# A change to a kernel

A Trainium2 kernel in Tile. Each change is traced through the code before it is run; then its result is given, and at the end why.

## The inputs

From the reference program:

~~~python
D_MODEL = 1024
BATCH = 1
SEQ = 512
DEPTH = 1
LRU_WIDTH = 1024
LRU_BLOCKS = 16
LRU_BLOCK_W = LRU_WIDTH // LRU_BLOCKS
CONV_WIDTH = 4
LRU_C = 8.0
HEAD_DIM = 64
N_Q_HEADS = 16
N_KV_HEADS = 4
Q_PER_KV = N_Q_HEADS // N_KV_HEADS
ATTN_WIDTH = N_Q_HEADS * HEAD_DIM
KV_WIDTH = N_KV_HEADS * HEAD_DIM
WINDOW = 128
BLOCK = 128
ROPE_THETA = 10000.0
D_FF = 2816
MACARON_SCALE = 0.5
NORM_EPS = 1e-6
MASK_VALUE = -1e30
IN_WIDTH = 2 * LRU_WIDTH + ATTN_WIDTH + 2 * KV_WIDTH + 2 * D_MODEL
IN_SPLITS = (
    LRU_WIDTH,
    2 * LRU_WIDTH,
    2 * LRU_WIDTH + ATTN_WIDTH,
    2 * LRU_WIDTH + ATTN_WIDTH + KV_WIDTH,
    2 * LRU_WIDTH + ATTN_WIDTH + 2 * KV_WIDTH,
    2 * LRU_WIDTH + ATTN_WIDTH + 2 * KV_WIDTH + D_MODEL,
)
kernel_name = "hybrid_rglru_swa_sink_macaron_block"
_drawn_inputs = setup_inputs
def setup_inputs(seed: int = 0) -> dict:
    key = jax.random.key(seed)
    ks = jax.random.split(key, 24)
    def nrm(k, shape, scale):
        return jax.random.normal(k, shape, jnp.float32) * scale
    def gain(k, shape):
        return 1.0 + 0.05 * jax.random.normal(k, shape, jnp.float32)
    u = jax.random.uniform(ks[13], (DEPTH, LRU_WIDTH), jnp.float32, minval=0.9, maxval=0.999)
    a0 = u ** (1.0 / LRU_C)
    lam = jnp.log(a0) - jnp.log1p(-a0)
    return {
        "x": nrm(ks[0], (BATCH, SEQ, D_MODEL), 1.0),
        "ffn1_pre_g": gain(ks[1], (DEPTH, D_MODEL)),
        "ffn1_w_gu": nrm(ks[2], (DEPTH, D_MODEL, 2 * D_FF), D_MODEL ** -0.5),
        "ffn1_w_down": nrm(ks[3], (DEPTH, D_FF, D_MODEL), D_FF ** -0.5),
        "ffn1_post_g": gain(ks[4], (DEPTH, D_MODEL)),
        "mix_pre_g": gain(ks[5], (DEPTH, D_MODEL)),
        "w_in": nrm(ks[6], (DEPTH, D_MODEL, IN_WIDTH), D_MODEL ** -0.5),
        "conv_w": nrm(ks[7], (DEPTH, CONV_WIDTH, LRU_WIDTH), CONV_WIDTH ** -0.5),
        "conv_b": nrm(ks[8], (DEPTH, LRU_WIDTH), 0.01),
        "lru_w_a": nrm(ks[9], (DEPTH, LRU_BLOCKS, LRU_BLOCK_W, LRU_BLOCK_W), LRU_BLOCK_W ** -0.5),
        "lru_b_a": nrm(ks[10], (DEPTH, LRU_WIDTH), 0.01),
        "lru_w_x": nrm(ks[11], (DEPTH, LRU_BLOCKS, LRU_BLOCK_W, LRU_BLOCK_W), LRU_BLOCK_W ** -0.5),
        "lru_b_x": nrm(ks[12], (DEPTH, LRU_WIDTH), 0.01),
        "lru_lambda": lam,
        "attn_sinks": nrm(ks[14], (DEPTH, N_Q_HEADS), 0.5),
        "w_proj_lru": nrm(ks[15], (DEPTH, LRU_WIDTH, D_MODEL), LRU_WIDTH ** -0.5),
        "w_proj_attn": nrm(ks[16], (DEPTH, ATTN_WIDTH, D_MODEL), ATTN_WIDTH ** -0.5),
        "w_out": nrm(ks[17], (DEPTH, D_MODEL, D_MODEL), D_MODEL ** -0.5),
        "mix_post_g": gain(ks[18], (DEPTH, D_MODEL)),
        "ffn2_pre_g": gain(ks[19], (DEPTH, D_MODEL)),
        "ffn2_w_gu": nrm(ks[20], (DEPTH, D_MODEL, 2 * D_FF), D_MODEL ** -0.5),
        "ffn2_w_down": nrm(ks[21], (DEPTH, D_FF, D_MODEL), D_FF ** -0.5),
        "ffn2_post_g": gain(ks[22], (DEPTH, D_MODEL)),
    }
def setup_inputs(seed=0):
    import zlib
    import numpy as np
    out = dict(_drawn_inputs(seed))
    spreads = {}
    factors = {'lru_b_a': 32.715, 'lru_b_x': 22.541, 'attn_sinks': 4.726, 'ffn2_post_g': 3.575}
    for name, (base, spread) in spreads.items():
        noise = np.random.default_rng([zlib.crc32(name.encode()), seed]).standard_normal(out[name].shape)
        drawn = base * np.exp(spread * noise) if base else spread * noise
        out[name] = __import__('jax').numpy.asarray(drawn.astype(out[name].dtype))
    for name, factor in factors.items():
        out[name] = (out[name] * factor).astype(out[name].dtype)
    return out
~~~

## The kernel

This version passes the check below.

~~~python
from contextlib import ExitStack
import concourse.bass as bass
import concourse.tile as tile
from concourse import mybir
from concourse.masks import make_identity
from concourse._compat import with_exitstack
F32 = mybir.dt.float32
F32R = mybir.dt.float32r
AF = mybir.ActivationFunctionType
ALU = mybir.AluOpType
AX = mybir.AxisListType
PSUM = bass.MemoryType.PSUM
DRAM = bass.MemoryType.DRAM
P = 128
Y0, Y1 = 2, 2
W0, W1 = 3, 2
TA = (6, 6, 5)
TF = {"b1": (3, 3, 3, 3), "b2": (3, 3, 3, 4)}
AT0, AT1 = (2, 3, 4, 5, 6, 7), (0, 1)
T = 512
NT = T // P
D = 1024
KD = D // P
FF = 2816
KF = FF // P
EPS = 1e-6
NH = 16
NKV = 4
HD = 64
SQRT_2_PI = 0.7978845608028654
GELU_C = 0.044715
@with_exitstack
def hybrid_block_kernel(ctx, tc, x, gains, gu1, dn1, w_x, w_gate, w_qkv, w_gl, w_ga, w_pl, w_pa,
                        w_o, gu2, dn2, vecs, bd, sinks, rope, mask, out):
    nc = tc.nc
    V, A, G, PE, SP = nc.vector, nc.scalar, nc.gpsimd, nc.tensor, nc.sync
    const = ctx.enter_context(tc.tile_pool(name="const", bufs=1))
    upool = ctx.enter_context(tc.tile_pool(name="upool", bufs=1))
    big = ctx.enter_context(tc.tile_pool(name="big", bufs=15))
    rawp = ctx.enter_context(tc.tile_pool(name="rawp", bufs=3))
    t4p = ctx.enter_context(tc.tile_pool(name="t4p", bufs=5))
    t2p = ctx.enter_context(tc.tile_pool(name="t2p", bufs=10))
    small = ctx.enter_context(tc.tile_pool(name="small", bufs=8))
    psum = ctx.enter_context(tc.tile_pool(name="psum", bufs=8, space=PSUM))
    dram = ctx.enter_context(tc.tile_pool(name="dram", bufs=1, space=DRAM))
    def bank(name):
        return psum.tile([P, 512], F32, name=name, tag="bank")
    def t4(name, dtype=F32):
        return t4p.tile([P, 1024], dtype, name=name, tag="t4")
    def t2(name, dtype=F32):
        return t2p.tile([P, 512], dtype, name=name, tag="t2")
    def b8(name, shape, dtype=F32):
        return big.tile(shape, dtype, name=name, tag="b8")
    def sm(name, n=1):
        return small.tile([P, n], F32, name=name, tag=f"sm{n}")
    worder = []
    for gu, dn in ((gu1, dn1), (gu2, dn2)):
        worder += [gu[j, i] for j in range(KF) for i in range(2)]
        worder += [dn[c] for c in range(KF)]
        if gu is gu1:
            worder += [w_x[c] for c in range(4)] + [w_qkv[0, i] for i in range(4)]
            worder += [w_x[c] for c in range(4, 8)] + [w_qkv[1, i] for i in range(4)]
            worder += [w_gate[c] for c in range(8)] + [w_qkv[2, i] for i in range(4)]
            worder += [w[c] for c in range(8) for w in (w_gl, w_pl)]
            worder += [w[c] for c in range(8) for w in (w_ga, w_pa)]
            worder += [w_o[c] for c in range(8)]
    AHEAD = 2
    RAHEAD = 3
    raws = []
    wready = []
    wdma = []
    wpos = [0]
    def wload(upto):
        while len(raws) < min(upto, len(worder)):
            n = len(raws)
            raw = rawp.tile([P, 1024], F32, name=f"wraw{n}", tag="wraw")
            wdma.append(SP.dma_start(raw, worder[n]))
            raws.append(raw)
    def wsplit(upto):
        while len(wready) < min(upto, len(worder)):
            n = len(wready)
            w = b8(f"w{n}", [P, 2, 1024], F32R)
            A.copy(w[:, 0, :], raws[n])
            V.tensor_tensor(out=w[:, 1, :], in0=raws[n], in1=w[:, 0, :].bitcast(F32),
                                               op=ALU.subtract)
            wready.append((w[:, 0, :], w[:, 1, :]))
            wload(n + 1 + RAHEAD)
    def wget():
        i = wpos[0]
        wpos[0] += 1
        wsplit(i + 1 + AHEAD)
        return wready[i]
    live = []
    def start(gen):
        n = next(gen, None)
        if n is not None:
            live.append([gen, n])
    def tick():
        for item in list(live):
            item[1] -= 1
            if item[1] <= 0:
                n = next(item[0], None)
                if n is None:
                    live.remove(item)
                else:
                    item[1] = n
    def mm3(o, ah, al, bh, bl, start, stop):
        PE.matmul(o, lhsT=ah, rhs=bh, start=start, stop=False)
        PE.matmul(o, lhsT=ah, rhs=bl, start=False, stop=False)
        PE.matmul(o, lhsT=al, rhs=bh, start=False, stop=stop)
    def gain_pair(i, n, name):
        t = b8(name, [P, 2, D])
        for j in range(n):
            (SP if name == "g_pre1" else A).dma_start(t[:, j, :], gains[i + j].partition_broadcast(P))
        return t[:, 0, :], t[:, 1, :]
    xv = x.rearrange("(t p) d -> t p d", p=P)
    ov = out.rearrange("(t p) d -> t p d", p=P)
    xin = []
    for t in range(NT):
        xt = b8(f"x_{t}", [P, 2, D])
        SP.dma_start(xt[:, 0, :], xv[t])
        xin.append(xt)
        if t == 0:
            g_pre = gain_pair(0, 1, "g_pre1")[0]
        if t >= 1:
            wload(t)
    ident = const.tile([P, P], F32, name="ident")
    make_identity(nc, ident)
    mhalf = const.tile([P, 1], F32, name="mhalf")
    G.memset(mhalf, -0.5)
    def rstd(ms, name):
        r = sm(name)
        G.tensor_tensor(out=r, in0=ms, in1=mhalf, op=ALU.pow)
        return r
    def new_u(name):
        uh = upool.tile([P, KD, T], F32R, name=f"{name}h", tag="uh")
        ul = upool.tile([P, KD, T], F32R, name=f"{name}l", tag="ul")
        return uh, ul
    def normalise(h, un, t, g, name):
        ms = sm(f"{name}ms{t}")
        A.activation(un, h, AF.Square, scale=1.0 / 32.0, accum_out=ms)
        me = sm(f"{name}me{t}")
        V.tensor_scalar_add(me, ms, EPS)
        r = rstd(me, f"{name}r{t}")
        V.scalar_tensor_tensor(out=un, in0=h, scalar=r, in1=g, op0=ALU.mult, op1=ALU.mult)
        return un
    def to_features(un, t, u, name):
        uh, ul = u
        for half in range(2):
            b = bank(f"{name}tp{t}{half}")
            for i in range(4):
                k = 4 * half + i
                PE.transpose(out=b[:, i * P:(i + 1) * P], in_=un[:, k * P:(k + 1) * P], identity=ident)
            bv = b.rearrange("p (k t) -> p k t", k=4)
            sl = (slice(None), slice(4 * half, 4 * half + 4), slice(t * P, (t + 1) * P))
            A.copy(uh[sl], bv)
            V.tensor_tensor(out=ul[sl], in0=bv, in1=uh[sl].bitcast(F32), op=ALU.subtract)
    def post_norm(banks, t, g, rh, scale, name, dst=None):
        ms2 = sm(f"{name}ps{t}", 2)
        res, h = rh[:, 0, :], rh[:, 1, :]
        junk = t4(f"{name}sq{t}")
        cols = (slice(0, 512), slice(512, 1024))
        for i in range(2):
            A.activation(junk[:, cols[i]], banks[i], AF.Square, scale=1.0 / 32.0, accum_out=ms2[:, i:i + 1])
            V.scalar_tensor_tensor(out=h[:, cols[i]], in0=banks[i], scalar=scale, in1=g[:, cols[i]],
                                   op0=ALU.mult, op1=ALU.mult)
        me = sm(f"{name}pe{t}")
        V.tensor_scalar(out=me, in0=ms2[:, 0:1], scalar1=ms2[:, 1:2], scalar2=EPS, op0=ALU.add, op1=ALU.add)
        r = rstd(me, f"{name}pr{t}")
        if dst is None:
            V.scalar_tensor_tensor(out=h, in0=h, scalar=r, in1=res, op0=ALU.mult, op1=ALU.add)
            return h
        for i in range(2):
            V.scalar_tensor_tensor(out=h[:, cols[i]], in0=h[:, cols[i]], scalar=r, in1=res[:, cols[i]],
                                   op0=ALU.mult, op1=ALU.add)
            (SP if i == 0 else A).dma_start(dst[:, cols[i]], h[:, cols[i]])
    def feat_chunk(b, w, u, tok):
        wh, wl = w
        for k in range(KD):
            ks = slice(k * P, (k + 1) * P)
            mm3(b[:, tok], wh[:, ks], wl[:, ks], u[0][:, k, tok], u[1][:, k, tok], k == 0, k == KD - 1)
    ALL = slice(0, T)
    HALVES = (slice(0, T // 2), slice(T // 2, T))
    def first_four(u, name, done):
        first = []
        for i in range(4):
            first.append((wget(), bank(f"{name}{i}")))
        for tok in HALVES:
            for i, (w, b) in enumerate(first):
                feat_chunk(b, w, u, tok)
                tick()
                if tok is HALVES[1]:
                    done(i, b)
    def split_chunk(p, ph, pl, i):
        A.copy(ph[:, i, :], p[:, i, :])
        V.tensor_tensor(out=pl[:, i, :], in0=p[:, i, :], in1=ph[:, i, :].bitcast(F32), op=ALU.subtract)
    def gate_up(u, name):
        ps = []
        sp = []
        def split(c):
            if c % 4 == 0:
                sp.append((b8(f"{name}ph{c // 4}", [P, 4, T], F32R), b8(f"{name}pl{c // 4}", [P, 4, T], F32R)))
            split_chunk(ps[c // 4], *sp[-1], c % 4)
        def chunk(c):
            if c + 2 < KF and c >= 2:
                split(c + 2)
            return sp[c // 4]
        def tail(j, bg, bu):
            if j % 4 == 0:
                ps.append(b8(f"{name}p{j // 4}", [P, 4, T]))
            s = t2(f"{name}s{j}")
            A.activation(s, bg, AF.Tanh, scale=0.5)
            V.scalar_tensor_tensor(out=s, in0=s, scalar=1.0, in1=bg, op0=ALU.add, op1=ALU.mult)
            V.scalar_tensor_tensor(out=ps[-1][:, j % 4, :], in0=s, scalar=0.5, in1=bu, op0=ALU.mult, op1=ALU.mult)
        bs = []
        def done(i, b):
            bs.append(b)
            if i % 2 == 1:
                tail(i // 2, bs[i - 1], b)
        first_four(u, f"{name}f", done)
        for j in range(2, KF):
            bb = []
            for i in range(2):
                w = wget()
                b = bank(f"{name}g{j}{i}")
                feat_chunk(b, w, u, ALL)
                tick()
                bb.append(b)
            tail(j, *bb)
            if j >= KF - 4:
                split(j - KF + 4)
        return chunk
    def token_out(chunk, n, epilogue, name, TAIL):
        banks = {}
        def block(t, c, w, half):
            ph, pl = chunks[c]
            ts_ = slice(t * P, (t + 1) * P)
            if (t, half) not in banks:
                banks[t, half] = bank(f"{name}o{t}{half}")
            ns = slice(half * 512, (half + 1) * 512)
            mm3(banks[t, half], ph[:, c % 4, ts_], pl[:, c % 4, ts_], w[0][:, ns], w[1][:, ns], c == 0, c == n - 1)
        chunks = {}
        tail = []
        for c in range(n):
            w = wget()
            chunks[c] = chunk(c)
            if c < n - TAIL:
                for t in range(NT):
                    for half in range(2):
                        block(t, c, w, half)
                tick()
            else:
                tail.append((c, w))
        for t in range(NT):
            for half in range(2):
                for c, w in tail:
                    block(t, c, w, half)
            start(epilogue(t, (banks[t, 0], banks[t, 1])))
            tick()
    def boundary(src, dst, g_post, g_pre, u, scale, name):
        rhs = []
        def residual():
            t = len(rhs)
            if t < NT:
                rh = b8(f"{name}rh{t}", [P, 2, D])
                A.dma_start(rh[:, 0, :], src[t])
                rhs.append(rh)
        residual()
        residual()
        def epilogue(t, banks):
            residual()
            h = post_norm(banks, t, g_post, rhs[t], scale, f"{name}q", dst[t] if g_pre is None else None)
            if g_pre is None:
                return
            un = normalise(h, t4(f"{name}un{t}"), t, g_pre, f"{name}n")
            A.dma_start(dst[t], h)
            yield TF[name][t]
            to_features(un, t, u, f"{name}n")
        return epilogue
    u1 = new_u("u1")
    def first_norm(t):
        un = normalise(xin[t][:, 0, :], xin[t][:, 1, :], t, g_pre, "n1")
        if t >= 2:
            yield t - 1
        to_features(un, t, u1, "n1")
    for t in range(NT):
        start(first_norm(t))
        if t < 2:
            wsplit(t + 1)
    chunk1 = gate_up(u1, "f1")
    g_post, g_pre = gain_pair(1, 2, "g_b1")
    u2 = new_u("u2")
    hs = [dram.tile([P, D], F32, name=f"h_spill{t}") for t in range(NT)]
    token_out(chunk1, KF, boundary(xv, hs, g_post, g_pre, u2, 0.5, "b1"), "f1", TA[0])
    vec = const.tile([P, 8, KD], F32, name="vec")
    sink = const.tile([P, NH], F32, name="sink")
    cs = const.tile([P, 2, NT, HD // 2], F32, name="cs")
    msk = const.tile([P, 2 * P], F32, name="msk")
    with tc.issue_after(wdma[2 * KF].ins):
        SP.dma_start(vec, vecs)
        SP.dma_start(sink, sinks.partition_broadcast(P))
        SP.dma_start(cs, rope)
        SP.dma_start(msk, mask)
    hb = const.tile([P, 2, KD], F32, name="hb")
    V.tensor_scalar_mul(hb, vec[:, 5:7, :], 0.5)
    lam = vec[:, 7, :]
    sp = const.tile([P, KD], F32, name="sp")
    z = const.tile([P, KD], F32, name="z")
    q2 = const.tile([P, KD], F32, name="q2")
    A.activation(z, lam, AF.Abs)
    A.activation(z, z, AF.Exp, scale=-1.0)
    V.tensor_scalar_add(q2, z, 2.0)
    V.reciprocal(q2, q2)
    V.tensor_tensor(out=z, in0=z, in1=q2, op=ALU.mult)
    V.tensor_tensor(out=q2, in0=z, in1=z, op=ALU.mult)
    V.tensor_scalar_mul(sp, q2, 1.0 / 17.0)
    for d in range(15, 1, -2):
        V.scalar_tensor_tensor(out=sp, in0=sp, scalar=1.0 / d, in1=q2, op0=ALU.add, op1=ALU.mult)
    V.scalar_tensor_tensor(out=sp, in0=sp, scalar=1.0, in1=z, op0=ALU.add, op1=ALU.mult)
    V.tensor_scalar(out=z, in0=lam, scalar1=-1.0, scalar2=0.0, op0=ALU.mult, op1=ALU.max)
    V.scalar_tensor_tensor(out=sp, in0=sp, scalar=2.0, in1=z, op0=ALU.mult, op1=ALU.add)
    nsp = const.tile([P, KD], F32, name="nsp")
    V.tensor_scalar_mul(nsp, sp, -4.0)
    bdt = []
    for i in range(2):
        raw = t4(f"bdraw{i}")
        A.dma_start(raw, bd[i])
        t = b8(f"bd{i}", [P, 2, D], F32R)
        A.copy(t[:, 0, :], raw)
        V.tensor_tensor(out=t[:, 1, :], in0=raw, in1=t[:, 0, :].bitcast(F32), op=ALU.subtract)
        bdt.append(t)
    def lru_chunk(c, b, a4, m4, bx4, last):
        i = c % 4
        xc = t2(f"xc{c}")
        A.activation(xc, b, AF.Identity, scale=vec[:, 3, c:c + 1], bias=vec[:, 4, c:c + 1])
        for s in range(1, 4):
            V.scalar_tensor_tensor(out=xc[:, s:], in0=b[:, :T - s], scalar=vec[:, 3 - s, c:c + 1], in1=xc[:, s:],
                                   op0=ALU.mult, op1=ALU.add)
        xh, xl = t2(f"xch{c}", F32R), t2(f"xcl{c}", F32R)
        A.copy(xh, xc)
        V.tensor_tensor(out=xl, in0=xc, in1=xh.bitcast(F32), op=ALU.subtract)
        yield Y1 if c >= 4 else Y0
        cb = slice(c * P, (c + 1) * P)
        br, bi = bank(f"r{c}"), bank(f"i{c}")
        mm3(br, bdt[0][:, 0, cb], bdt[0][:, 1, cb], xh, xl, True, True)
        mm3(bi, bdt[1][:, 0, cb], bdt[1][:, 1, cb], xh, xl, True, True)
        tr = t2(f"tr{c}")
        A.activation(tr, br, AF.Tanh, scale=0.5, bias=hb[:, 0, c:c + 1])
        ti = bx4[:, i, :]
        A.activation(ti, bi, AF.Tanh, scale=0.5, bias=hb[:, 1, c:c + 1])
        V.scalar_tensor_tensor(out=ti, in0=ti, scalar=1.0, in1=xc, op0=ALU.add, op1=ALU.mult)
        A.activation(a4[:, i, :], tr, AF.Exp, scale=nsp[:, c:c + 1], bias=nsp[:, c:c + 1])
        A.activation(tr, tr, AF.Tanh, scale=nsp[:, c:c + 1], bias=nsp[:, c:c + 1])
        A.activation(m4[:, i, :], a4[:, i, :], AF.Square)
        V.scalar_tensor_tensor(out=m4[:, i, :], in0=m4[:, i, :], scalar=1.0, in1=tr, op0=ALU.add, op1=ALU.mult)
        if not last:
            return
        yield 1
        V.tensor_scalar_min(m4, m4, 0.0)
        A.activation(m4, m4, AF.Sqrt, scale=-0.25)
        for i in range(4):
            yield 1
            V.tensor_tensor(out=bx4[:, i, :], in0=bx4[:, i, :], in1=m4[:, i, :], op=ALU.mult)
            V.tensor_tensor_scan(out=m4[:, i, :], data0=a4[:, i, :], data1=bx4[:, i, :], initial=0.0,
                                 op0=ALU.mult, op1=ALU.add)
    hl = []
    def x_group(gi):
        a4, m4, bx4 = (b8(f"{n}{gi}", [P, 4, T]) for n in ("la", "lm", "lb"))
        hl.append(m4)
        cr = range(4 * gi, 4 * gi + 4)
        if gi == 0:
            first_four(u2, "x", lambda c, b: start(lru_chunk(c, b, a4, m4, bx4, c == cr[-1])))
        else:
            for c in cr:
                w = wget()
                b = bank(f"x{c}")
                feat_chunk(b, w, u2, ALL)
                tick()
                start(lru_chunk(c, b, a4, m4, bx4, c == cr[-1]))
    def qkv_group(gi, unit=lambda i: None):
        bs = [bank(f"qkv{gi}_{t}") for t in range(NT)]
        for kk in range(4):
            wh, wl = wget()
            for t in range(NT):
                for k2 in range(2):
                    k = 2 * kk + k2
                    ns = slice(k2 * 512, (k2 + 1) * 512)
                    ts_ = slice(t * P, (t + 1) * P)
                    mm3(bs[t], u2[0][:, k, ts_], u2[1][:, k, ts_], wh[:, ns], wl[:, ns], k == 0, k == KD - 1)
            tick()
            unit(kk)
        return bs
    def rotate(b, n, t, name):
        zv = b[:, :n * HD].rearrange("p (h e) -> p h e", e=HD // 2)
        sh = [P, 2 * n, HD // 2]
        za, zb = t2(f"{name}a"), t2(f"{name}b")
        av = za[:, :n * HD].rearrange("p (h e) -> p h e", e=HD // 2)
        bv = zb[:, :n * HD].rearrange("p (h e) -> p h e", e=HD // 2)
        V.tensor_tensor(out=av, in0=zv, in1=cs[:, 0, t:t + 1, :].broadcast_to(sh), op=ALU.mult)
        V.tensor_tensor(out=bv, in0=zv, in1=cs[:, 1, t:t + 1, :].broadcast_to(sh), op=ALU.mult)
        a5 = av.rearrange("p (h two) e -> p h two e", two=2)
        b5 = bv.rearrange("p (h two) e -> p h two e", two=2)
        G.tensor_tensor(out=a5[:, :, 0, :], in0=a5[:, :, 0, :], in1=b5[:, :, 1, :], op=ALU.subtract)
        G.tensor_tensor(out=a5[:, :, 1, :], in0=a5[:, :, 1, :], in1=b5[:, :, 0, :], op=ALU.add)
        return za[:, :n * HD].rearrange("p (h e) -> p h e", e=HD)
    def kv_tile(b, t, kp, vt):
        ko = rotate(b, NKV, t, f"ko{t}")
        ks = t4(f"ks{t}", F32R).rearrange("p (s g u e) -> p s g u e", s=2, g=NKV, u=2)
        kb = ko.rearrange("p g (u e) -> p g u e", u=1).broadcast_to([P, NKV, 2, HD])
        A.copy(ks[:, 0], kb)
        V.tensor_tensor(out=ks[:, 1], in0=kb, in1=ks[:, 0].bitcast(F32), op=ALU.subtract)
        vv = b[:, NKV * HD:].rearrange("p (g e) -> p g e", e=HD)
        A.copy(vt[:, t, :, 0, :], vv)
        V.tensor_tensor(out=vt[:, t, :, 1, :], in0=vv, in1=vt[:, t, :, 0, :].bitcast(F32), op=ALU.subtract)
        yield 1 + t
        for s in range(2):
            b = bank(f"kt{t}{s}")
            for g in range(NKV):
                PE.transpose(out=b[:, g * P:(g + 1) * P],
                             in_=ks[:, s, g].rearrange("p u e -> p (u e)").bitcast(F32), identity=ident)
            for i in range(2):
                bv = b[:, 2 * i * P:(2 * i + 2) * P].rearrange("p (g k) -> p g k", g=2)
                if s == 0:
                    A.copy(kp[i][:, s, t], bv)
                else:
                    V.tensor_copy(kp[i][:, s, t], bv)
    def q_tile(b, t, gi, qt):
        qo = rotate(b, 8, t, f"qo{gi}{t}")
        qs = t4(f"qs{gi}{t}", F32R).rearrange("p (h s e) -> p h s e", h=8, s=2)
        A.copy(qs[:, :, 0, :], qo)
        V.tensor_tensor(out=qs[:, :, 1, :], in0=qo, in1=qs[:, :, 0, :].bitcast(F32), op=ALU.subtract)
        yield 1 + t
        for half in range(2):
            b = bank(f"qtp{gi}{t}{half}")
            for i in range(4):
                PE.transpose(out=b[:, i * P:(i + 1) * P],
                             in_=qs[:, 4 * half + i].rearrange("p s e -> p (s e)").bitcast(F32), identity=ident)
            bv = b.rearrange("p (h k) -> p h k", h=4)
            dst = qt[t // 2][:, t % 2, 4 * half:4 * half + 4, :]
            if half == 0:
                A.copy(dst, bv)
            else:
                V.tensor_copy(dst, bv)
    def attend(g, n, qt, kp, vt, y):
        nm = f"at{g}{n}"
        nk = 1 if n == 0 else 2
        W = nk * P
        tiles = slice(n - nk + 1, n + 1)
        s = t4(f"{nm}s")[:, :4 * W].rearrange("p (h w) -> p h w", h=4)
        mk = msk[:, 2 * P - W:].rearrange("p (o w) -> p o w", o=1).broadcast_to([P, 2, W])
        for half in range(2):
            b = bank(f"{nm}b{half}")
            for i in range(2):
                q = qt[n // 2][:, n % 2, (g % 2) * 4 + 2 * half + i, :]
                o = b[:, i * W:(i + 1) * W].rearrange("p (a k) -> p a k", a=nk)
                for sgn in range(2):
                    PE.matmul(o, lhsT=q, rhs=kp[g // 2][:, sgn, tiles, g % 2, :], start=sgn == 0, stop=sgn == 1)
            V.scalar_tensor_tensor(out=s[:, 2 * half:2 * half + 2, :],
                                   in0=b[:, :2 * W].rearrange("p (h w) -> p h w", h=2), scalar=HD ** -0.5, in1=mk,
                                   op0=ALU.mult, op1=ALU.add)
        sk = sink[:, 4 * g:4 * g + 4]
        mx = sm(f"{nm}m", 4)
        V.reduce_max(mx, s, axis=AX.X)
        V.tensor_tensor(out=mx, in0=mx, in1=sk, op=ALU.max)
        es = sm(f"{nm}e", 4)
        V.tensor_tensor(out=es, in0=sk, in1=mx, op=ALU.subtract)
        V.tensor_scalar_mul(mx, mx, -1.0)
        ss = sm(f"{nm}ss", 4)
        for j in range(4):
            A.activation(s[:, j, :], s[:, j, :], AF.Exp, bias=mx[:, j:j + 1], accum_out=ss[:, j:j + 1])
        A.activation(es, es, AF.Exp)
        V.tensor_tensor(out=ss, in0=ss, in1=es, op=ALU.add)
        V.reciprocal(ss, ss)
        G.tensor_tensor(out=s, in0=s, in1=ss.rearrange("p (h o) -> p h o", o=1).broadcast_to([P, 4, W]), op=ALU.mult)
        yield W0
        pt = []
        for kb in range(nk):
            b = bank(f"{nm}t{kb}")
            for j in range(4):
                PE.transpose(out=b[:, j * P:(j + 1) * P], in_=s[:, j, kb * P:(kb + 1) * P], identity=ident)
            ph, pl = t2(f"{nm}ph{kb}", F32R), t2(f"{nm}pl{kb}", F32R)
            A.copy(ph, b)
            V.tensor_tensor(out=pl, in0=b, in1=ph.bitcast(F32), op=ALU.subtract)
            pt.append((ph, pl))
        yield W1
        o = bank(f"{nm}o")
        for kb in range(nk):
            v = vt[:, n - nk + 1 + kb, g].rearrange("p s e -> p (s e)")
            for i in range(2):
                PE.matmul(o, lhsT=v, rhs=pt[kb][i], start=kb + i == 0, stop=kb + i == nk)
        r = g % 2
        own, oth = slice(HD * r, HD * r + HD), slice(HD * (1 - r), HD * (1 - r) + HD)
        tmp = t2(f"{nm}c")
        A.copy(tmp[own, :], o[oth, :])
        V.tensor_tensor(out=y[own, :, n * P:(n + 1) * P], in0=o[own, :].rearrange("p (h q) -> p h q", h=4),
                        in1=tmp[own, :].rearrange("p (h q) -> p h q", h=4), op=ALU.add)
    yl = []
    def gate_chunk(c):
        w = wget()
        b = bank(f"gt{c}")
        feat_chunk(b, w, u2, ALL)
        if c % 4 == 0:
            yl.append((b8(f"ylh{c}", [P, 4, T], F32R), b8(f"yll{c}", [P, 4, T], F32R)))
        p = t2(f"gp{c}")
        A.activation(p, b, AF.Square)
        V.scalar_tensor_tensor(out=p, in0=p, scalar=1.0 / GELU_C, in1=b, op0=ALU.add, op1=ALU.mult)
        A.activation(p, p, AF.Tanh, scale=SQRT_2_PI * GELU_C)
        V.scalar_tensor_tensor(out=p, in0=p, scalar=1.0, in1=b, op0=ALU.add, op1=ALU.mult)
        V.scalar_tensor_tensor(out=p, in0=p, scalar=0.5, in1=hl[c // 4][:, c % 4, :], op0=ALU.mult, op1=ALU.mult)
        yh, yo = yl[-1]
        A.copy(yh[:, c % 4, :], p)
        V.tensor_tensor(out=yo[:, c % 4, :], in0=p, in1=yh[:, c % 4, :].bitcast(F32), op=ALU.subtract)
        tick()
    def sig_gate(c, src, name):
        w = wget()
        b = bank(f"{name}g{c}")
        feat_chunk(b, w, u2, ALL)
        s = t2(f"{name}s{c}")
        A.activation(s, b, AF.Tanh, scale=0.5)
        tick()
        wh, wl = wget()
        b = bank(f"{name}p{c}")
        for k in range(KD):
            ks = slice(k * P, (k + 1) * P)
            sh, sl = src[k // 4]
            mm3(b, wh[:, ks], wl[:, ks], sh[:, k % 4, :], sl[:, k % 4, :], k == 0, k == KD - 1)
        tick()
        return s, b
    x_group(0)
    bs = qkv_group(0)
    kp = [b8(f"kp{i}", [P, 2, NT, 2, P], F32R) for i in range(2)]
    vt = b8("vt", [P, NT, NKV, 2, HD], F32R)
    for t in range(NT):
        start(kv_tile(bs[t], t, kp, vt))
    x_group(1)
    def q_group(gi, unit=lambda i: None):
        bs = qkv_group(1 + gi, unit)
        qt = [b8(f"qt{gi}{i}", [P, 2, 8, P], F32R) for i in range(2)]
        for t in range(NT):
            start(q_tile(bs[t], t, gi, qt))
        return qt
    q0 = q_group(0)
    y0 = b8("ya0", [P, 4, T])
    todo = [(g, n) for n in range(NT) for g in range(2)]
    def next_attend(*a):
        if todo:
            g, n = todo.pop(0)
            start(attend(g, n, q0 if g < 2 else q1, kp, vt, y0 if g < 2 else y1))
    for c in range(KD):
        gate_chunk(c)
        if c in AT0:
            next_attend()
    q1 = q_group(1, lambda i: next_attend() if i in AT1 else None)
    y1 = b8("ya1", [P, 4, T])
    ya = []
    def split_y(src, name):
        d = b8(f"{name}h", [P, 4, T], F32R), b8(f"{name}l", [P, 4, T], F32R)
        ya.append(d)
        for i in range(4):
            split_chunk(src, *d, i)
            yield 1
    m1 = []
    todo += [(g, n) for n in range(NT) for g in range(2, 4)]
    for c in range(KD):
        s, b = sig_gate(c, yl, "gl")
        if c % 4 == 0:
            m1.append(b8(f"m1{c}", [P, 4, T]))
        V.scalar_tensor_tensor(out=m1[-1][:, c % 4, :], in0=s, scalar=1.0, in1=b, op0=ALU.add, op1=ALU.mult)
        if c == 2:
            start(split_y(y0, "ya0"))
        next_attend()
        if c % 2 == 1:
            next_attend()
    while live:
        tick()
    start(split_y(y1, "ya1"))
    while live:
        tick()
    mg = []
    for c in range(KD):
        s, b = sig_gate(c, ya, "ga")
        if c % 4 == 0:
            mg.append((b8(f"mgh{c}", [P, 4, T], F32R), b8(f"mgl{c}", [P, 4, T], F32R)))
        V.scalar_tensor_tensor(out=s, in0=s, scalar=1.0, in1=b, op0=ALU.add, op1=ALU.mult)
        V.tensor_tensor(out=s, in0=s, in1=m1[c // 4][:, c % 4, :], op=ALU.add)
        mh, ml = mg[-1]
        A.mul(mh[:, c % 4, :], s, 0.5)
        V.scalar_tensor_tensor(out=ml[:, c % 4, :], in0=s, scalar=0.5, in1=mh[:, c % 4, :].bitcast(F32),
                               op0=ALU.mult, op1=ALU.subtract)
    g_post, g_pre = gain_pair(3, 2, "g_b2")
    u3 = new_u("u3")
    hs2 = [dram.tile([P, D], F32, name=f"h2_spill{t}") for t in range(NT)]
    token_out(lambda c: mg[c // 4], KD, boundary(hs, hs2, g_post, g_pre, u3, 1.0, "b2"), "wo", TA[1])
    chunk2 = gate_up(u3, "f2")
    g_post, _ = gain_pair(5, 1, "g_b3")
    token_out(chunk2, KF, boundary(hs2, ov, g_post, None, None, 0.5, "b3"), "f2", TA[2])
_VECS = ["conv_b", "lru_b_a", "lru_b_x", "lru_lambda"]
def _layout(inputs):
    import numpy as np
    c = np.ascontiguousarray
    f = {k: np.asarray(v)[0] for k, v in inputs.items()}
    a = {}
    a["x"] = c(f["x"])
    a["gains"] = np.stack([f[n] for n in ("ffn1_pre_g", "ffn1_post_g", "mix_pre_g", "mix_post_g",
                                          "ffn2_pre_g", "ffn2_post_g")])
    def gu(w):
        return c(w.reshape(KD, P, 2, KF, P).transpose(3, 2, 1, 0, 4).reshape(KF, 2, P, D))
    def chunks(w):
        return c(w.reshape(KD, P, KD, P).transpose(2, 1, 0, 3).reshape(KD, P, D))
    a["gu1"], a["dn1"] = gu(f["ffn1_w_gu"]), c(f["ffn1_w_down"].reshape(KF, P, D))
    w = f["w_in"]
    a["w_x"], a["w_gate"] = chunks(w[:, D:2 * D]), chunks(w[:, :D])
    qkv = np.stack([w[:, 3072:3584], w[:, 2048:2560], w[:, 2560:3072]])
    a["w_qkv"] = c(qkv.reshape(3, 4, 2, P, 512).transpose(0, 1, 3, 2, 4).reshape(3, 4, P, 1024))
    a["w_gl"], a["w_ga"] = chunks(w[:, 3584:4608]), chunks(w[:, 4608:])
    a["w_pl"] = chunks(f["w_proj_lru"])
    wa = f["w_proj_attn"].reshape(2, 2, 4, HD, D).transpose(0, 2, 1, 3, 4).reshape(D, D)
    a["w_pa"] = chunks(wa)
    a["w_o"] = c(f["w_out"].reshape(KD, P, D))
    a["gu2"], a["dn2"] = gu(f["ffn2_w_gu"]), c(f["ffn2_w_down"].reshape(KF, P, D))
    vec = [f["conv_w"][i] for i in range(4)] + [f[n] for n in _VECS]
    a["vecs"] = c(np.stack(vec).reshape(8, KD, P).transpose(2, 0, 1))
    bd = np.zeros((2, 2, HD, KD, 2, HD), np.float32)
    wb = np.stack([f["lru_w_a"], f["lru_w_x"]]).reshape(2, KD, 2, HD, HD)
    for r in range(2):
        bd[:, r, :, :, r, :] = wb[:, :, r].transpose(0, 2, 1, 3)
    a["bd"] = bd.reshape(2, P, D)
    a["sinks"] = f["attn_sinks"]
    half = HD // 2
    inv = (10000.0 ** (-np.arange(half) / half)).astype(np.float32)
    ang = np.arange(T, dtype=np.float32)[:, None] * inv[None, :]
    a["rope"] = c(np.stack([np.cos(ang), np.sin(ang)]).astype(np.float32).reshape(2, NT, P, half).transpose(2, 0, 1, 3))
    qi, si = np.arange(P)[:, None], np.arange(2 * P)[None, :]
    a["mask"] = np.where((si > qi) & (si <= qi + P), 0.0, -1e30).astype(np.float32)
    return a
_OUTS = [((1, 512, 1024), "float32")]
def kernel(**inputs):
    import numpy as _np
    import concourse.bacc as _bacc
    import concourse.tile as _tile
    from concourse import mybir as _mybir
    from concourse.bass_utils import run_bass_kernel_spmd as _run
    nc = _bacc.Bacc("TRN2", target_bir_lowering=False, num_devices=1)
    arrays, args = {}, []
    for name, a in _layout(inputs).items():
        arrays[f"in_{name}_dram"] = a
        args.append(nc.dram_tensor(f"in_{name}_dram", a.shape, _mybir.dt.from_np(a.dtype), kind="ExternalInput").ap())
    shape, dtype = _OUTS[0]
    o = nc.dram_tensor("out_0_dram", shape, _mybir.dt.from_np(_np.dtype(dtype)), kind="ExternalOutput").ap()
    args.append(o[0])
    with _tile.TileContext(nc) as tc:
        hybrid_block_kernel(tc, *args)
    r = _run(nc, [arrays], core_ids=[0])
    return r.results[0]["out_0_dram"]
~~~

## The check

Each version is built for the chip and then run in the instruction-level simulator with its race detector on. The run must end, and the outputs must be finite and agree with the reference within bounds. A version can fail by a data race, a semaphore race, a deadlock, NaN or inf, wrong values, a read of memory that it has not written, or a refusal by the build. The simulator fills memory that was never written with NaN and refuses most reads of bytes that still belong to an earlier tile. Tile gives a tile its slot at its first write; tiles of one tag take their slots in the order in which the code first writes them, while other ready work may be reordered; a deadlock over slots is found when the kernel is built.

## Change 1, to the kernel above

~~~diff
--- before.py
+++ after.py
@@ -16,7 +16,7 @@
 W0, W1 = 3, 2
 TA = (6, 6, 5)
 TF = {"b1": (3, 3, 3, 3), "b2": (3, 3, 3, 4)}
-AT0, AT1 = (2, 3, 4, 5, 6, 7), (0, 1)
+AT0, AT1 = (1, 2,  3, 4, 5, 6,7), ()
 T = 512
 NT = T // P
 D = 1024
@@ -82,7 +82,7 @@
             w = b8(f"w{n}", [P, 2, 1024], F32R)
             A.copy(w[:, 0, :], raws[n])
             V.tensor_tensor(out=w[:, 1, :], in0=raws[n], in1=w[:, 0, :].bitcast(F32),
-                                               op=ALU.subtract)
+                            op=ALU.subtract)
             wready.append((w[:, 0, :], w[:, 1, :]))
             wload(n + 1 + RAHEAD)
     def wget():
~~~

### Trace

1. Hunks.
- Hunk 1: `AT0` goes from (2..7) to (1..7), `AT1` from (0, 1) to (). This touches when `next_attend()` pops `todo`, so the trace order of `attend` against `q_tile`, `q_group(1)` and `split_y(y0)`; tiles `q0`, `y0`; tags `bank` (8), `t4` (5), `t2` (10), `sm4` (8), `b8` (15).
- Hunk 2: whitespace in `wsplit`; no operand changes.

2. Count of pops. `todo` starts with 8 entries: (0,0),(1,0),(0,1),(1,1),(0,2),(1,2),(0,3),(1,3). Before: 6 + 2 = 8 pops ahead of `todo +=`. After: 7 + 0 = 7. Entry (1,3) stays at the head of `todo` and is popped in the `gl` loop at c=0. That loop calls `next_attend` 8 + 4 = 12 times for 9 entries: c=0 (1,3); c=1 (2,0),(3,0); c=2 (2,1); c=3 (3,1),(2,2); c=4 (3,2); c=5 (2,3),(3,3). All 16 attends run; g=1 still selects `q0` and `y0`.

3. Earlier start: is `q0` written before each read? `q_tile(t)` yields `1 + t`, so `qt` block t is traced at tick t+1 after `q_group(0)`; `gate_chunk` ticks once each. Block 0 at c=0, block 1 at c=1, block 2 at c=2, block 3 at c=3. Attend with n=0 starts after c=1 and c=2, n=1 after c=3 and c=4, n=2 after c=5, c=6, n=3 after c=7. Each write is traced first. `kp` and `vt` finish within the four ticks of `x_group(1)`. Closed.

4. Late (1,3): when is its `y0` write traced? `start` runs `attend` to `yield W0` (3 ticks), then `yield W1` (2 ticks), then `V.tensor_tensor(out=y[own, :, n * P:(n + 1) * P], ...)`. `sig_gate` ticks twice. Started after c=0: ticks a, b in c=1; ticks c, d in c=2, with transposes at tick c and counter 2, down to 1 at tick d; tick e is the first in c=3 and traces the write of `y0[64:128, :, 384:512]`.

5. The reader. `if c == 2: start(split_y(y0, "ya0"))` runs right after `sig_gate(2)`, that is after tick d. `start` calls `next(gen)`, which runs `split_chunk(src, *d, 0)` at once: `A.copy(ph[:, 0, :], p[:, 0, :])` reads `y0[:, 0, 0:512]` on all 128 partitions. Is `y0[64:128, 0, 384:512]` written by then? Only (1,3) writes it: r=1 gives `own` = 64:128, n=3 gives columns 384:512. That write is traced at tick e, after this read. Tile draws dependencies from trace order, so the later write waits for the read; the read sees bytes that `y0` never wrote, on every schedule.

6. Comparison with the passing version: (1,3) started after tick kk=1 of `qkv_group(2)`; ticks kk=2, kk=3, then c=0 first tick (transposes), c=0 second, c=1 first (write). That is ahead of the split at c=2. The change moves the write four ticks later, past the read by one tick.

7. Remaining heads. At tick e, `live` holds (1,3) ahead of `split_y`, so the write precedes `split_chunk` for i=1, 2, 3. Only head row i=0 is affected: 64 partitions × 128 columns.

8. What the bytes hold. `y0` is `b8("ya0", [P, 4, T])`, one of 15 slots of tag `b8`, each 8 KiB per partition. More than 44 weight tiles `w{n}` of shape [P, 2, 1024] have cycled through these slots in `gate_up`, each fully written. So the slot carries an earlier tile's data; the unwritten region still belongs to that tile, and the simulator refuses the read rather than returning NaN.

9. Slots, a fault the build would find first. `q0` (two `b8` tiles) now lives until the scores of (1,3), traced after `gl` c=0. At that point: prefetched weights about 2 to 3, `kp` 2, `vt` 1, `q0` 2, `q1` 2, `y0` 1, `yl` 4, `m1` 1 = 15 to 16 at the peak; `hl` (2) is freed after gate c=7, `y1` takes no slot until its first write in c=3. During `sig_gate(0)`: fixed 12 (`kp` 2, `vt`, `q0` 2, `q1` 2, `y0`, `yl` 4). The `wget` for w_pl[0] (index i) splits up to i+2: w_gl[0] is released by matmuls traced earlier, so live are i, i+1, i+2 = 15. Then `m1` is written after the w_pl[0] matmuls, which release i: 12 + 2 + 1 = 15. The scores of (1,3) follow and release `q0`; they need `t4` and `bank` slots only. The count fits exactly, with every release traced ahead of the write needing it.

10. `bank`, `t4`, `t2`: attends overlap at one per tick as before in the gate loop; during `qkv_group(2)` no new attend starts, which lowers bank demand beside the four `qkv` banks. In the `gl` loop the starts are shifted by one entry with the same spacing; `q_tile` for `q1` holds `t4` for t=2, 3 plus one score tile at c=0, under 5. No cycle shows.

11. Weighing. The slot count in step 9 is tight but closes. The read in step 5 is certain: `split_chunk` reads `y0[64:128, 0, 384:512]` before attend (1,3) writes it, and the bytes belong to an earlier `b8` tile. The forecast is a refused read of unwritten tile memory.

Verdict before the run: it reads memory that it has not written, or goes out of bounds (chance of passing: 3 in 100).

### Result

The version read memory that it had not written, or went out of bounds.

~~~text
RuntimeError: Attempt to read data for sbuf tensor ya0_3544 (id: 357) accessed memory that's potentially conflicting with
  - w86_3679 (line 53, id: 370)
~~~

## Trying a fix

Step 5 found it, with the timing of step 4 and the bytes of step 8. `ya0_3544` (id 357) is `y0`; `w86_3679` (id 370) is the weight of `gate_chunk(4)`, an earlier tile on that slot. The split must be traced after attend (1,3) writes.

~~~diff
--- before.py
+++ after.py
@@ -567,5 +567,5 @@
             m1.append(b8(f"m1{c}", [P, 4, T]))
         V.scalar_tensor_tensor(out=m1[-1][:, c % 4, :], in0=s, scalar=1.0, in1=b, op0=ALU.add, op1=ALU.mult)
-        if c == 2:
+        if c == 3:
             start(split_y(y0, "ya0"))
         next_attend()
~~~

The write of (1,3) is traced in the first tick of `sig_gate(3)`, so a split started after that call reads a whole `y0`. The new risk is `b8`: `y0` now lives beside `y1` and both `ya0` halves up to the second `m1` tile, with 14 fixed tiles of 15. Weight matmuls and the remaining splits need no new `b8` slot, so they can release slots. A deadlock looks unlikely. Chance of passing: 88 in 100.

The patched version passed the check.

The patched version passed, so the write of (1,3) now precedes the split and `b8` still builds; it was not run on a chip. It cures the fault and keeps `AT0, AT1`, giving up one chunk of the split's early start. Popping (1,3) earlier would also serve. In the forecast, "14 fixed tiles of 15" is false: `kp[0]` and the first `q1` tile are released by then, leaving 12, or 13 with the second `m1` tile.

## Why change 1 failed

The rule comes from the code and the message: the simulator refuses most reads of a tile's bytes that come, in trace order, before the tile's write of them.

The same reader stands in the kernel before the change. There `AT1 = (0, 1)` started (1,3) inside `qkv_group(2)`, which put its write ahead of the split.

By the code, a chip would be harmed too: stale weight values would replace head 4 for tokens 384 to 511 (not run).

The trace in hindsight. The forecast of the trace was right. Steps 4 and 5 decided it, and their tick counts hold.

Step 9, "first write in c=3": (2,0) starts after c=1, so `y1` is first written in c=4.

Step 9, "fixed 12" and "fits exactly": the second `q1` tile is first written in c=1, and only the second `q0` tile lives until the scores of (1,3), since the first (blocks 0 and 1) is last read by (1,1), started after gate c=4. So "`q0` (two `b8` tiles)" is false too; the fixed count during `sig_gate(0)` is 10 and the peak there 13.

The result settles the slot doubts of steps 9 and 10, since the kernel built, and confirms step 8's refused read rather than NaN. The trace named no second fault, and the patched version showed none.

To carry over. When a change moves the start of a tick-driven generator in a Tile kernel, count the pops and the ticks to each of its writes, and compare those points with the trace position of the first reader of the same bytes.
